# A change to a kernel

A Trainium2 kernel in Tile. Each change is traced through the code before it is run; then its result is given, and at the end why.

## The inputs

From the reference program:

~~~python
D_MODEL = 1024
BATCH = 1
SEQ = 256
DEPTH = 1
D_MIX = D_MODEL
LRU_WIDTH = D_MIX // 4
LRU_BLOCKS = 4
LRU_CONV = 4
LRU_C = 8.0
HG_HEADS = 4
HG_DK = 64
HG_DV = 64
HG_CHUNK = 64
ATT_HEADS = 8
ATT_HD = 64
MOBA_BLOCK = 256
MOBA_TOPK = 3
Q_BLOCK = 64
D_FF = 4 * D_MODEL
EPS = 1e-6
NEG = -1e30
TINY = 1e-30
SPLITS = (LRU_WIDTH, LRU_WIDTH,
          HG_HEADS * HG_DK, HG_HEADS * HG_DK, HG_HEADS * HG_DV, HG_HEADS * HG_DV,
          ATT_HEADS * ATT_HD, ATT_HEADS * ATT_HD, ATT_HEADS * ATT_HD)
D_IN = sum(SPLITS)
D_OUT_CAT = LRU_WIDTH + HG_HEADS * HG_DV + ATT_HEADS * ATT_HD
GLA_HEADS = 4
GLA_DK = 128
GLA_DV = 256
GLA_RANK = 16
GLA_TAU = 16.0
GLA_CHUNK = 64
GLA_QK = GLA_HEADS * GLA_DK
GLA_V = GLA_HEADS * GLA_DV
SGU_GROUPS = 8
SGU_CH = D_MODEL // SGU_GROUPS
SGU_W = SGU_GROUPS * SGU_CH
SGU_CHUNK = 128
PEER_HEADS = 8
PEER_NKEYS = 128
PEER_NEXP = PEER_NKEYS * PEER_NKEYS
PEER_DQ = 256
PEER_TOPK = 16
PEER_BLOCK = 128
IN_WIDTH = sum(IN_SIZES)
def setup_inputs(seed=0):
    out = dict(first_inputs(seed))
    for name, value in second_inputs(seed + 1).items():
        if name != "x":
            out[name + "_2"] = value
    return out
def setup_inputs(seed=0):
    import zlib
    import numpy as np
    out = dict(_drawn_inputs(seed))
    spreads = {}
    factors = {'lru_ba': 8.0,
     'lru_bx': 8.0,
     'hg_norm_w': 4.724,
     'lru_out_norm': 2.936,
     'b_ada_2': 4.011,
     'norm1_w_2': 8.0,
     'b_alpha_2': 8.0,
     'gla_norm_w_2': 8.0,
     'sgu_ln_w_2': 8.0,
     'sgu_ln_b_2': 8.0,
     'sgu_b_2': 8.0,
     'norm2_w_2': 8.0,
     'peer_w_q_2': 8.0,
     'peer_keys1_2': 8.0,
     'peer_keys2_2': 8.0,
     'peer_down_2': 8.0,
     'peer_up_2': 8.0,
     'final_norm_w_2': 2.818}
    for name, (base, spread) in spreads.items():
        noise = np.random.default_rng([zlib.crc32(name.encode()), seed]).standard_normal(out[name].shape)
        drawn = base * np.exp(spread * noise) if base else spread * noise
        out[name] = __import__('jax').numpy.asarray(drawn.astype(out[name].dtype))
    for name, factor in factors.items():
        out[name] = (out[name] * factor).astype(out[name].dtype)
    return out
~~~

## The kernel

This version passes the check below. Parts that the changes do not touch are left out, as marked.

~~~python
import math
from contextlib import ExitStack
import concourse.bass as bass
import concourse.tile as tile
from concourse import mybir
from concourse._compat import with_exitstack
F32 = mybir.dt.float32
F32R = mybir.dt.float32r
I32 = mybir.dt.int32
U32 = mybir.dt.uint32
AF = mybir.ActivationFunctionType
ALU = mybir.AluOpType
AX = mybir.AxisListType
PSUM = bass.MemoryType.PSUM
D = 1024
T = 256
P = 128
EPS = 1e-6
TINY = 1e-30
NPAIR = 64
NFIRST = 20
NSTORE = 44
# ... lines 23 to 31 left out
ROW = {"nf": 0, "glan": 1, "slw": 2, "slb": 3, "bg1": 4, "bg2": 5, "fn": 6}
@with_exitstack
def tile_kernel(ctx: ExitStack, tc: tile.TileContext, x, win, wout, ff1, ff2, wada, win2, walr, wout2, wq,
                down, up, gates, wau, sguw, keys, cols, rows, out):
    nc = tc.nc
    V, A, G, E, S = nc.vector, nc.scalar, nc.gpsimd, nc.tensor, nc.sync
    cp = ctx.enter_context(tc.tile_pool(name="cp", bufs=1))
    sp = ctx.enter_context(tc.tile_pool(name="sp", bufs=1))
    sm = ctx.enter_context(tc.tile_pool(name="sm", bufs=4))
# ... lines 41 to 43 left out
    def bank(name, tag="st"):
        return psm.tile([P, 512], F32, tag=tag, name=name)
    def work(name):
        return bank(name, "wk")
# ... lines 48 to 50 left out
    xpool = cx.enter_context(tc.tile_pool(name="xpool", bufs=1))
    xs = xpool.tile([P, 2, D], F32, name="xs")
    xr = x.rearrange("(a p) d -> p a d", p=P)
    for tt in range(2):
# ... lines 55 to 57 left out
    def col(name, i=0, n=1):
        o = COL[name][0] + i
        return colt[:, o:o + n]
    it = cp.tile([P, P], I32, name="it")
    G.iota(it, pattern=[[1, P]], base=0, channel_multiplier=0)
    isd = cp.tile([P, P], I32, name="isd")
    G.iota(isd, pattern=[[0, P]], base=0, channel_multiplier=1)
    xo = cp.tile([P, P], I32, name="xo")
    V.tensor_tensor(xo, it, isd, op=ALU.bitwise_xor)
    gt = cp.tile([P, P], F32, name="gt")
    V.tensor_tensor(gt, it, isd, op=ALU.is_gt)
    ident = cp.tile([P, P], F32, name="ident")
# ... lines 70 to 89 stand in the diff
            S.dma_start(raw, src)
        hi = sp.tile([P, 1024], F32R, name="whi", tag="whi", bufs=3)
# ... lines 92 to 97 stand in the diff
        hh, hl = h
        for k in range(8):
            E.matmul(po, wh[:, k], hh[:, k], start=(k == 0), stop=False)
            E.matmul(po, wh[:, k], hl[:, k], start=False, stop=False)
            E.matmul(po, wl[:, k], hh[:, k], start=False, stop=(k == 7))
    def mm_n(pos, w, h, k0, first, last):
        wh, wl = (a.rearrange("p (k n) -> p k n", k=2) for a in w)
        hh, hl = h
        for k in range(2):
            for tt in range(2):
                ts = slice(tt * P, (tt + 1) * P)
                f, l = first and k == 0, last and k == 1
                E.matmul(pos[tt], hh[:, k0 + k, ts], wh[:, k], start=f, stop=False)
                E.matmul(pos[tt], hh[:, k0 + k, ts], wl[:, k], start=False, stop=False)
                E.matmul(pos[tt], hl[:, k0 + k, ts], wh[:, k], start=False, stop=l)
    hhi = cp.tile([P, 8, T], F32R, name="hhi")
    hlo = cp.tile([P, 8, T], F32R, name="hlo")
    H = (hhi, hlo)
    def split(src, hi, lo, scale=None):
        if scale is None:
            A.activation(hi, src, AF.Copy)
            V.tensor_sub(lo, src, hi.bitcast(F32))
# ... lines 120 to 152 stand in the diff
                    split(pt[:, a], hhi[:, k], hlo[:, k], scale[:, k:k + 1])
                else:
                    tm = wp.tile([P, T], F32, name="tm", tag="tm", bufs=2)
                    V.tensor_scalar(tm, pt[:, a], scale[:, k:k + 1], shift[:, k:k + 1],
                                    op0=ALU.mult, op1=ALU.add)
                    split(tm, hhi[:, k], hlo[:, k])
    def last_n(px, srcs, ks, hs):
        ws = [tuple(a.rearrange("p (k n) -> p k n", k=2) for a in w) for w in srcs]
        hh, hl = hs
        for tt in range(2):
            ts = slice(tt * P, (tt + 1) * P)
            for n in range(2):
                wh, wl = ws[n]
                for k in range(2):
                    E.matmul(px[n][tt], hh[:, ks + k, ts], wh[:, k], start=False, stop=False)
                    E.matmul(px[n][tt], hh[:, ks + k, ts], wl[:, k], start=False, stop=False)
# ... lines 169 to 201 stand in the diff
        R = w1.tile([P, T], F32, name="R")
        A.activation(R, prr[:, 0:T], AF.Copy)
        RB = R[:, None, :].to_broadcast([P, 2, T])
# ... lines 205 to 211 left out
        bd = w1.tile([P, P], F32, name="bd")
        V.tensor_scalar(bd, xo, 64.0, None, op0=ALU.is_lt)
        rel = w1.tile([P, 3, P], F32, name="rel")
        for i, b in enumerate((0, P, 0)):
            G.iota(rel[:, i], pattern=[[-1, P]], base=b, channel_multiplier=1,
                   allow_small_or_imprecise_dtypes=True)
            if b == 0:
                G.affine_select(out=rel[:, i], in_=rel[:, i], pattern=[[-1, P]], compare_op=ALU.is_ge,
                                fill=3e32, base=0, channel_multiplier=1)
        cmask = w1.tile([P, 2 * T], F32, name="cmask")
        V.memset(cmask, 1.0)
        V.memset(cmask.rearrange("p (c i) -> p c i", i=64)[:, :, 0:1], 0.0)
# ... lines 224 to 230 stand in the diff
        lbr = w1.tile([P, 2], F32, name="lbr")
        V.reciprocal(lbr, lbe)
# ... lines 233 to 239 left out
        V.tensor_scalar(lbm, lbv, TINY, None, op0=ALU.max)
# ... lines 241 to 244 left out
        V.tensor_scalar(den, ab, 2.0, None, op0=ALU.add)
# ... lines 246 to 257 left out
        V.tensor_scalar(nl, col("lam", 0, 2), -1.0, 0.0, op0=ALU.mult, op1=ALU.max)
        m2sp = w1.tile([P, 2], F32, name="m2sp")
        V.scalar_tensor_tensor(m2sp, pl, 2.0, nl, op0=ALU.mult, op1=ALU.add)
# ... lines 261 to 269 stand in the diff
                mm_t(v[:, a], chunk(win[i + a]), H)
            return v
        zf = w1.tile([P, 2, T], F32, name="zf")
        V.tensor_tensor(zf, tpair(0, "pzf"), RB, op=ALU.mult)
        sf = w1.tile([P, 2, T], F32, name="sf")
# ... lines 275 to 280 stand in the diff
        A.activation(qs, zq, AF.Sigmoid)
        V.tensor_mul(qs, qs, zq)
# ... lines 283 to 292 left out
        qe = w1.tile([P, 2, T], F32, name="qe")
        G.tensor_tensor(qe, qs, eb, op=ALU.mult)
# ... lines 295 to 299 left out
        G.tensor_tensor(kd, kd, kT, op=ALU.mult)
# ... lines 301 to 341 left out
        G.tensor_scalar(gy, gy, 0.044715, 1.0, op0=ALU.mult, op1=ALU.add)
        G.tensor_tensor(gy, gy, yy, op=ALU.mult)
        A.activation(gy, gy, AF.Tanh, scale=math.sqrt(2.0 / math.pi))
        V.scalar_tensor_tensor(gy, gy, 1.0, yy, op0=ALU.add, op1=ALU.mult)
        th = w1.tile([P, 2, 2, T], F32, name="th")
        for w_ in range(2):
# ... lines 348 to 359 left out
        V.scalar_tensor_tensor(aa, t2, 1.0, rd, op0=ALU.add, op1=ALU.mult)
        V.memset(aa[:, 1, 0:1], 0.0)
        A.activation(t2, t2, AF.Sqrt, scale=-1.0)
# ... lines 363 to 369 left out
        V.scalar_tensor_tensor(hl_, hl_, 0.5, gy, op0=ALU.mult, op1=ALU.mult)
# ... lines 371 to 376 left out
        V.tensor_scalar(rl, pv[:, 0:T], 1.0 / T, EPS, op0=ALU.mult, op1=ALU.add)
        A.activation(rl, rl, AF.Sqrt)
        V.reciprocal(rl, rl)
        yhi = w1.tile([P, 8, T], F32R, name="yhi")
        ylo = w1.tile([P, 8, T], F32R, name="ylo")
# ... lines 382 to 389 stand in the diff
        for i in range(2):
            V.tensor_tensor(ka[:, 2 * i:2 * i + 2], tpair(16 + 2 * i, "zck"), RB, op=ALU.mult)
        asum = w1.tile([P, 2, 8], F32, name="asum")
        def att_s(h):
            e, hf = divmod(h, 2)
            r = slice(64 * hf, 64 * hf + 64)
            pc = bank("psc")[:, 0:384].rearrange("p (a l) -> p a l", a=3)
            E.matmul(pc[:, 0], qa[r, e, 0:P], ka[r, e, 0:P], start=True, stop=True)
            E.matmul(pc[:, 1:3], qa[r, e, P:T], ka[r, e, :], start=True, stop=True)
            sc = w1.tile([P, 3, P], F32, name="sc", tag="sc", bufs=3)
            V.scalar_tensor_tensor(sc, rel, -(2.0 ** -(h + 1)), pc, op0=ALU.mult, op1=ALU.add)
            mx = sm.tile([P, 2], F32, name="mx")
            V.tensor_reduce(mx[:, 0:1], sc[:, 0], axis=AX.X, op=ALU.max, negate=True)
# ... lines 403 to 408 stand in the diff
            pT = w1.tile([P, 3, P], F32, name="pT", tag="pT", bufs=8)
            if h % 2:
                V.tensor_copy(pT, pq)
            else:
                A.activation(pT, pq, AF.Copy)
            return pT
        def att_v(h, pT):
            hs = slice(h * 64, h * 64 + 64)
# ... lines 417 to 432 stand in the diff
        for tt in range(2):
            for e in range(2):
                E.transpose(pk[:, tt, e * P:e * P + P], kd[:, e, tt * P:tt * P + P], ident)
        V.tensor_copy(kdn, pk)
        po = work("po")
        pov = po.rearrange("p (a c) -> p a c", a=2)
        first = True
        for e in range(2):
            for tt in range(2):
                for hf in range(2):
                    h = 2 * e + hf
                    E.matmul(pov[:, tt, h * 64:h * 64 + 64], att[hf][:, 2 * e + tt], vb[:, tt, h * 64:h * 64 + 64],
# ... lines 445 to 468 stand in the diff
        V.tensor_reduce(ss8, o2, axis=AX.X, op=ALU.add)
        v8 = sm.tile([P, 8], F32, name="v8")
        V.tensor_scalar(v8, ss8, 1.0 / 64, EPS, op0=ALU.mult, op1=ALU.add)
        r8 = rsqrt(v8, 8)
# ... lines 473 to 475 left out
        pt = work("pyb").rearrange("p (a t) -> p a t", a=2)
        for e in range(2):
            for tt in range(2):
                E.transpose(pt[:, e, tt * P:tt * P + P], gb[:, tt, e * P:e * P + P], ident)
        split(pt, yhi[:, 2:4], ylo[:, 2:4], col("hgn"))
        pn = [acc("zcv0"), acc("zcv1")]
        for kp in range(4):
# ... lines 483 to 490 stand in the diff
        oa = w1.tile([P, 2, 512], F32, name="oa")
        for tt in range(2):
# ... lines 493 to 503 stand in the diff
            for a in range(2):
                j = 2 * i + a
                split(pt[:, a], yhi[:, 4 + j], ylo[:, 4 + j], col("aon", j))
        px = [[acc(f"px{n}{tt}") for tt in range(2)] for n in range(2)]
        for i, kp in enumerate((0, 1, 2)):
            for n in range(2):
                mm_n(px[n], chunk(wout[n, kp]), (yhi, ylo), 2 * kp, i == 0, False)
        last_n(px, [chunk(wout[n, 3]) for n in range(2)], 6, (yhi, ylo))
        for tt in range(2):
            for n in range(2):
                sl = xs[:, tt, n * 512:(n + 1) * 512]
                V.tensor_add(sl, sl, px[n][tt])
# ... lines 516 to 522 stand in the diff
    gate1 = row(w2, "bg1")
    gate2 = row(w2, "bg2")
    glan = row(w2, "glan")
    slw = row(w2, "slw")
    slb = row(w2, "slb")
    with ExitStack() as c1:
# ... lines 529 to 545 stand in the diff
                mm_t(po[:, a], chunk(ff1[2 * j + a]), H)
            u = wf.tile([P, 2, T], F32, name="u", tag="u", bufs=2)
            A.activation(u, po, AF.Relu)
# ... lines 549 to 553 left out
        def ff_b(j, u):
            if j == 15:
                last_n(px, [chunk(ff2[n, j]) for n in range(2)], 0, u)
                return
# ... lines 558 to 597 stand in the diff
    V.tensor_scalar(ge, xo, 64.0, None, op0=ALU.is_lt)
    cau = wn.tile([P, P], U32, name="cau")
    tge = wn.tile([P, P], F32, name="tge")
    V.tensor_tensor(tge, it, isd, op=ALU.is_ge)
    V.tensor_mul(cau, ge, tge)
    cm2 = wn.tile([P, D], F32, name="cm2")
    V.memset(cm2, 1.0)
# ... lines 605 to 611 stand in the diff
    S.dma_start(r3[:, :, 0:16], walr)
    plr = bank("plr")
    mm_t(plr[:, 0:T], chunk(None, raw), H)
    alr = wn.tile([16, T], F32, name="alr")
# ... lines 616 to 626 left out
    A.activation(nz, nz, AF.Ln, bias=1.0)
    V.scalar_tensor_tensor(zz, zz, 0.0, nz, op0=ALU.min, op1=ALU.subtract)
# ... lines 629 to 632 left out
    A.activation(eg, gc, AF.Exp, scale=1.0 / 16)
    en = nz
    A.activation(en, gc, AF.Exp, scale=-1.0 / 16)
# ... lines 636 to 639 left out
    A.activation(et, et, AF.Exp, scale=1.0 / 16)
# ... lines 641 to 653 left out
    def nat2(i, name):
        pn_ = [acc(name + "0"), acc(name + "1")]
        for kp in range(4):
            mm_n(pn_, chunk(win2[i + kp]), H, 2 * kp, kp == 0, kp == 3)
        return pn_
    vg = wn.tile([P, 2, D], F32, name="vg")
    for n in range(2):
        pn = nat2(8 + 4 * n, "zv")
        for tt in range(2):
            A.activation(vg[:, tt, n * 512:(n + 1) * 512], pn[tt], AF.Copy)
    ktn = wn.tile([P, 2, 512], F32, name="ktn")
    for tt in range(2):
# ... lines 666 to 671 left out
    for tt in range(2):
        pa = work("pga").rearrange("p (h t) -> p h t", h=4)
        ts = slice(tt * P, tt * P + P)
# ... lines 675 to 679 left out
    for c in range(3):
        tt, r = divmod(c, 2)
        rs = slice(64 * r, 64 * r + 64)
        for h in range(4):
            pd = bank("pgd")
            E.matmul(pd[:, 0:T], ktn[rs, tt, h * P:h * P + P], vg[rs, tt, h * T:h * T + T], start=True, stop=True)
            sn = wn.tile([P, T], F32, name="gs", tag=f"gs{c}{h}", bufs=1)
# ... lines 687 to 691 left out
    sv = wn.tile([P, 2, D], F32, name="sv")
    svs = sm.tile([P, 4], F32, name="svs")
    for n in range(2):
        pn = nat2(16 + 4 * n, "zsv")
        for tt in range(2):
            A.activation(sv[:, tt, n * 512:(n + 1) * 512], pn[tt], AF.Gelu, accum_out=svs[:, 2 * tt + n:2 * tt + n + 1])
    su = wn.tile([P, 2, D], F32, name="su")
    for n in range(2):
# ... lines 700 to 706 stand in the diff
    V.tensor_scalar(mu, mu, 1.0 / D, None, op0=ALU.mult)
    for tt in range(2):
# ... lines 709 to 749 stand in the diff
            o_ = og[h // 2][:, h % 2]
            vv = vg[:, tt, h * T:h * T + T]
            E.matmul(o_, aT[:, tt, h], vv, start=(h % 2 == 0), stop=False, skip_group_check=True)
            for r_ in range(2):
# ... lines 754 to 758 left out
        for h in range(4):
            junk = wn.tile([P, T], F32, name="jk", tag="jk", bufs=1)
            A.activation(junk, og[h // 2][:, h % 2], AF.Square, accum_out=s4[:, h:h + 1])
        V.tensor_scalar(s4, s4, 1.0 / T, EPS, op0=ALU.mult, op1=ALU.add)
# ... lines 763 to 782 stand in the diff
            V.tensor_tensor(rr[:, tt, sl], px[n][tt], gate1[:, sl], op=ALU.mult)
# ... lines 784 to 790 stand in the diff
    S.dma_start(xd, xs)
    S.dma_start(gd2, gate2[0:1, :])
# ... lines 793 to 800 left out
    G.iota(iof, pattern=[[1, P]], base=0, channel_multiplier=0, allow_small_or_imprecise_dtypes=True)
    def exp_a(j):
# ... lines 803 to 805 left out
        at_ = ap.tile([P, 2, T], F32, name="at_", tag="at", bufs=NSTORE)
        A.activation(at_, po_, AF.Gelu)
        return at_
    at = {}
# ... lines 810 to 816 stand in the diff
            for a in range(2):
                mm_t(po_[:, a], chunk(wq[2 * i + a]), H)
# ... lines 819 to 827 left out
        G.iota(iop, pattern=[[1, 50]], base=0, channel_multiplier=0, allow_small_or_imprecise_dtypes=True)
# ... lines 829 to 831 left out
        for tt in range(2):
            v16 = wt.tile([P, 16, 16], F32, name="v16", tag="v16", bufs=1)
            x16 = wt.tile([P, 16, 16], U32, name="x16", tag="x16", bufs=1)
            for hs in range(16):
                s_ = sco[tt][:, hs]
# ... lines 837 to 844 left out
            x4 = xf.rearrange("p (h s) k -> p h s k", s=2)
# ... lines 846 to 888 left out
            gg = wt.tile([P, 8, 16], F32, name="gg", tag="gg", bufs=1)
# ... lines 890 to 903 left out
    with ExitStack() as c3:
        wg = c3.enter_context(tc.tile_pool(name="wg", bufs=2))
        nxt = NFIRST
        ib = iof[:, None, :].to_broadcast([P, 4, P])
        for b in range(16):
            stg = wg.tile([P, P, 16], F32, name="stg")
            for q in range(4):
                t0 = b * 16 + q * 4
                sl = slice(t0, t0 + 4)
# ... lines 913 to 933 left out
    py = [[acc(f"py{n}{tt}") for tt in range(2)] for n in range(2)]
    with ExitStack() as c3:
# ... lines 936 to 938 left out
        def exp_b(j):
# ... lines 940 to 945 left out
            for a in range(2):
                V.tensor_tensor(pp[:, a].rearrange("p (b t) -> p b t", t=16),
                                at[j][:, a].rearrange("p (b t) -> p b t", t=16), grs[0][:, :, 2 * a8 + a], op=ALU.mult)
# ... lines 949 to 986 stand in the diff
    def pt(w):
        k, n = w.shape
        return w.reshape(8, P, n // P, P).transpose(2, 1, 0, 3).reshape(n // P, P, 1024)
    def pn(w):
# ... lines 991 to 1007 left out
    q, k, v, r, lr, su, sv, ga, gb = (w[:, o[i]:o[i + 1]] for i in range(9))
# ... lines 1009 to 1034 left out
def kernel(**inputs):
# ... lines 1036 to 1041 left out
    for name in _INS:
        v = packed[name]
        arrays[f"in_{name}_dram"] = v
        args.append(nc.dram_tensor(f"in_{name}_dram", v.shape, mybir.dt.from_np(v.dtype), kind="ExternalInput").ap())
    args.append(nc.dram_tensor("out_0_dram", (T, D), F32, kind="ExternalOutput").ap())
# ... lines 1047 to 1050 left out
~~~

## The check

Each version is built for the chip and then run in the instruction-level simulator with its race detector on. The run must end, and the outputs must be finite and agree with the reference within bounds. A version can fail by a data race, a semaphore race, a deadlock, NaN or inf, wrong values, a read of memory that it has not written, or a refusal by the build. The simulator fills memory that was never written with NaN and refuses most reads of bytes that still belong to an earlier tile. Tile gives a tile its slot at its first write; tiles of one tag take their slots in the order in which the code first writes them, while other ready work may be reordered; a deadlock over slots is found when the kernel is built.

## Change 1, to the kernel above

~~~diff
--- before.py
+++ after.py
@@ -70,20 +70,22 @@
     V.tensor_scalar(ident, xo, 0.0, None, op0=ALU.is_equal)
     ones = cp.tile([P, P], F32, name="ones")
     V.memset(ones, 1.0)
-    def rsqrt(v, n):
-        i = sm.tile([P, n], I32, name="rs_i", tag=f"rsi{n}")
+    def rsqrt(v, n, tag=""):
+        tag = f"{tag}{n}"
+        i = sm.tile([P, n], I32, name="rs_i", tag="rsi" + tag)
         V.tensor_scalar(i, v.bitcast(I32), 1, None, op0=ALU.logical_shift_right)
-        y = sm.tile([P, n], I32, name="rs_y", tag=f"rsy{n}")
+        y = sm.tile([P, n], I32, name="rs_y", tag="rsy" + tag)
         V.tensor_scalar(y, i, -1, 0x5F3759DF, op0=ALU.mult, op1=ALU.add)
         y = y.bitcast(F32)
         for _ in range(3):
-            a = sm.tile([P, n], F32, name="rs_a", tag=f"rsa{n}")
+            a = sm.tile([P, n], F32, name="rs_a", tag="rsa" + tag)
             V.tensor_mul(a, y, y)
             V.scalar_tensor_tensor(a, a, -0.5, v, op0=ALU.mult, op1=ALU.mult)
-            z = sm.tile([P, n], F32, name="rs_z", tag=f"rsz{n}")
+            z = sm.tile([P, n], F32, name="rs_z", tag="rsz" + tag)
             V.scalar_tensor_tensor(z, a, 1.5, y, op0=ALU.add, op1=ALU.mult)
             y = z
         return y
+    side = [None, 0]
     def chunk(src, raw=None):
         if raw is None:
             raw = sp.tile([P, 1024], F32, name="raw", tag="raw", bufs=4)
@@ -92,6 +94,9 @@
         A.activation(hi, raw, AF.Copy)
         lo = sp.tile([P, 1024], F32R, name="wlo", tag="wlo", bufs=3)
         V.tensor_sub(lo, raw, hi.bitcast(F32))
+        side[1] += 1
+        if side[0] is not None and side[1] % 2 == 0:
+            next(side[0], None)
         return hi, lo
     def mm_t(po, w, h, nk=8, fresh=True):
         wh, wl = (a.rearrange("p (k n) -> p k n", k=8) for a in w)
@@ -120,33 +125,32 @@
         else:
             A.activation(hi, src, AF.Identity, scale=scale)
             V.scalar_tensor_tensor(lo, src, scale, hi.bitcast(F32), op0=ALU.mult, op1=ALU.subtract)
-    def rstd_of(src, wp, n=D, both=False):
-        ss = sm.tile([P, 2], F32, name="ss")
-        for tt in range(2):
-            if both:
-                junk = wp.tile([P, n], F32, name="junk", tag=f"junk{tt}", bufs=1)
-            else:
-                junk = wp.tile([P, n], F32, name="junk", tag="junk", bufs=1)
-            if tt == 0 or not both:
-                A.activation(junk, src[:, tt], AF.Square, accum_out=ss[:, tt:tt + 1])
-            else:
-                V.scalar_tensor_tensor(junk, src[:, tt], 1.0, src[:, tt], op0=ALU.mult, op1=ALU.mult,
-                                       accum_out=ss[:, tt:tt + 1])
-        v = sm.tile([P, 2], F32, name="var")
-        V.tensor_scalar(v, ss, 1.0 / n, EPS, op0=ALU.mult, op1=ALU.add)
-        return rsqrt(v, 2)
+    def sumsq(eng, src, junk, out_):
+        if eng is A:
+            A.activation(junk, src, AF.Square, accum_out=out_)
+        else:
+            V.scalar_tensor_tensor(junk, src, 1.0, src, op0=ALU.mult, op1=ALU.mult, accum_out=out_)
+    def rstd_of(src, wp, n=D, engs=(A, A), tags=None):
+        r = []
+        for tt in range(2):
+            ss = sm.tile([P, 1], F32, name="ss")
+            junk = wp.tile([P, n], F32, name="junk", tag=tags[tt] if tags else f"junk{engs[tt] is A}", bufs=1)
+            sumsq(engs[tt], src[:, tt], junk, ss)
+            V.tensor_scalar(ss, ss, 1.0 / n, EPS, op0=ALU.mult, op1=ALU.add)
+            r.append(rsqrt(ss, 1, f"r{tt}"))
+        return r
     def norm_to_T(src, wp, scale, shift=None, r=None):
         xn = src
         if r is not None:
             xn = wp.tile([P, 2, D], F32, name="xn", tag="xn", bufs=1)
-            A.activation(xn[:, 0], src[:, 0], AF.Identity, scale=r[:, 0:1])
-            V.tensor_scalar(xn[:, 1], src[:, 1], r[:, 1:2], None, op0=ALU.mult)
+            A.activation(xn[:, 0], src[:, 0], AF.Identity, scale=r[0])
+            V.tensor_scalar(xn[:, 1], src[:, 1], r[1], None, op0=ALU.mult)
+        pts = [(bank if k2 % 2 else work)("ptr").rearrange("p (a t) -> p a t", a=2) for k2 in range(4)]
+        for tt in range(2):
+            for k in range(8):
+                E.transpose(pts[k // 2][:, k % 2, tt * P:(tt + 1) * P], xn[:, tt, k * P:(k + 1) * P], ident)
         for k2 in range(4):
-            pt = (bank if k2 % 2 else work)("ptr").rearrange("p (a t) -> p a t", a=2)
-            for a in range(2):
-                for tt in range(2):
-                    E.transpose(pt[:, a, tt * P:(tt + 1) * P],
-                                xn[:, tt, (2 * k2 + a) * P:(2 * k2 + a + 1) * P], ident)
+            pt = pts[k2]
             for a in range(2):
                 k = 2 * k2 + a
                 if shift is None:
@@ -169,33 +173,38 @@
                     E.matmul(px[n][tt], hl[:, ks + k, ts], wh[:, k], start=False, stop=(k == 1))
     modc = cp.tile([P, 48], F32, name="modc")
     silc = cp.tile([P, 8], F32, name="silc")
-    def ada(n, dst=None):
-        am = w2.tile([P, 512], F32, name="am", tag="am", bufs=2)
-        for kp in range(4):
-            raw = sp.tile([P, 1024], F32, name="rawa", tag="raw", bufs=4)
-            S.dma_start(raw, wada[n, kp])
-            for k in range(2):
-                w = raw[:, k * 512:(k + 1) * 512]
-                s = silc[:, 2 * kp + k:2 * kp + k + 1]
-                if kp + k == 0:
-                    V.tensor_scalar(am, w, s, None, op0=ALU.mult)
-                else:
-                    V.scalar_tensor_tensor(am, w, s, am, op0=ALU.mult, op1=ALU.add)
-        po = work("ada")
-        if dst is None:
-            for j in range(4):
-                E.matmul(po[:, j:j + 1], am[:, j * P:(j + 1) * P], ones[:, 0:1], start=True, stop=True)
-            V.tensor_add(modc[:, n * 4:n * 4 + 4], po[:, 0:4], col("bada", n * 4, 4))
-        else:
-            E.matmul(po, ones, am, start=True, stop=True)
-            V.tensor_add(dst, po, dst)
+    def ada_steps():
+        for n in range(12):
+            am = w2.tile([P, 512], F32, name="am", tag="am", bufs=2)
+            for kp in range(4):
+                raw = sp.tile([P, 1024], F32, name="rawa", tag="raw", bufs=4)
+                S.dma_start(raw, wada[n, kp])
+                for k in range(2):
+                    w = raw[:, k * 512:(k + 1) * 512]
+                    s = silc[:, 2 * kp + k:2 * kp + k + 1]
+                    if kp + k == 0:
+                        V.tensor_scalar(am, w, s, None, op0=ALU.mult)
+                    else:
+                        V.scalar_tensor_tensor(am, w, s, am, op0=ALU.mult, op1=ALU.add)
+                if kp < 3:
+                    yield
+            po = work("ada")
+            if n in (4, 5, 10, 11):
+                dst = (gate1 if n < 6 else gate2)[:, n % 2 * 512:n % 2 * 512 + 512]
+                E.matmul(po, ones, am, start=True, stop=True)
+                V.tensor_add(dst, po, dst)
+            else:
+                for j in range(4):
+                    E.matmul(po[:, j:j + 1], am[:, j * P:(j + 1) * P], ones[:, 0:1], start=True, stop=True)
+                V.tensor_add(modc[:, n * 4:n * 4 + 4], po[:, 0:4], col("bada", n * 4, 4))
+            yield
     with ExitStack() as c1:
         w1 = c1.enter_context(tc.tile_pool(name="w1", bufs=1))
         norm_to_T(xs, w1, col("norm_mix", 0, 8))
-        r1 = rstd_of(xs, w1)
+        r1 = rstd_of(xs, w1, engs=(V, V), tags=("qa", "ka"))
         dg = w1.tile([P, 2, P], F32, name="dg")
         for tt in range(2):
-            V.tensor_scalar(dg[:, tt], ident, r1[:, tt:tt + 1], None, op0=ALU.mult)
+            V.tensor_scalar(dg[:, tt], ident, r1[tt], None, op0=ALU.mult)
         prr = bank("prr")
         for tt in range(2):
             E.matmul(prr[:, tt * P:tt * P + P], ones, dg[:, tt], start=True, stop=True)
@@ -224,7 +233,7 @@
         gw = w1.tile([P, 4, P], F32, name="gw")
         G.memset(gw, 0.0)
         for b in range(2):
-            A.dma_start(gw[64 * b:64 * b + 64, :, 64 * b:64 * b + 64], gates[64 * b:64 * b + 64])
+            G.dma_start(gw[64 * b:64 * b + 64, :, 64 * b:64 * b + 64], gates[64 * b:64 * b + 64])
         lbe = w1.tile([P, 2], F32, name="lbe")
         V.tensor_sub(lbe, col("lb", 0, 2), col("lb", 0, 2))
         A.activation(lbe, lbe, AF.Exp)
@@ -261,9 +270,6 @@
         V.tensor_scalar(m2sp, m2sp, -2.0, None, op0=ALU.mult)
         hb = w1.tile([P, 4], F32, name="hb")
         V.tensor_scalar(hb, col("ba", 0, 4), 0.5, None, op0=ALU.mult)
-        sg = w1.tile([P, 8], F32, name="sg")
-        A.activation(sg, col("c", 0, 8), AF.Sigmoid)
-        V.tensor_mul(silc, sg, col("c", 0, 8))
         def tpair(i, name):
             v = acc(name).rearrange("p (a t) -> p a t", a=2)
             for a in range(2):
@@ -275,6 +281,9 @@
         A.activation(sf, zf, AF.Sigmoid)
         kT = w1.tile([P, 2, T], F32, name="kT")
         A.activation(kT, zf, AF.Sigmoid, scale=-1.0)
+        sg = w1.tile([P, 8], F32, name="sg")
+        tc.keep_in_program_order(A.activation(sg, col("c", 0, 8), AF.Sigmoid))
+        V.tensor_mul(silc, sg, col("c", 0, 8))
         zq = w1.tile([P, 2, T], F32, name="zq")
         V.tensor_tensor(zq, tpair(2, "pzq"), RB, op=ALU.mult)
         qs = zf
@@ -382,8 +391,8 @@
         for e in range(2):
             V.scalar_tensor_tensor(s3[:, e], hl_[:, e], col("lon", e), rl, op0=ALU.mult, op1=ALU.mult)
         split(s3, yhi[:, 0:2], ylo[:, 0:2])
-        qa = w1.tile([P, 4, T], F32, name="qa")
-        ka = w1.tile([P, 4, T], F32, name="ka")
+        qa = w1.tile([P, 4, T], F32, name="qa", tag="qa")
+        ka = w1.tile([P, 4, T], F32, name="ka", tag="ka")
         for i in range(2):
             V.scalar_tensor_tensor(qa[:, 2 * i:2 * i + 2], tpair(12 + 2 * i, "zcq"), 0.125, RB, op0=ALU.mult,
                                    op1=ALU.mult)
@@ -403,6 +412,8 @@
             V.tensor_reduce(mx[:, 1:2], sc[:, 1:3], axis=AX.XY, op=ALU.max, negate=True)
             A.activation(sc[:, 0], sc[:, 0], AF.Exp, bias=mx[:, 0:1], accum_out=asum[:, 0, h:h + 1])
             A.activation(sc[:, 1:3], sc[:, 1:3], AF.Exp, bias=mx[:, 1:2], accum_out=asum[:, 1, h:h + 1])
+            return sc
+        def att_t(h, sc):
             pq = bank("ppt")[:, 0:384].rearrange("p (a l) -> p a l", a=3)
             for i in range(3):
                 E.transpose(pq[:, i], sc[:, i], ident)
@@ -417,16 +428,20 @@
             E.matmul(pav[0][:, hs], pT[:, 0], va[:, 0, hs], start=True, stop=True)
             E.matmul(pav[1][:, hs], pT[:, 1], va[:, 0, hs], start=True, stop=False)
             E.matmul(pav[1][:, hs], pT[:, 2], va[:, 1, hs], start=False, stop=True)
-        pTs = [att_s(h) for h in range(8)]
+        scs, pTs = [att_s(0), att_s(1)], []
+        for h in range(8):
+            pTs.append(att_t(h, scs[h]))
+            if h < 6:
+                scs.append(att_s(h + 2))
         pn = [acc("zbi0"), acc("zbi1")]
         for kp in range(4):
             mm_n(pn, chunk(win[4 + kp]), H, 2 * kp, kp == 0, kp == 3)
         vb = w1.tile([P, 2, T], F32, name="vb")
         gb = w1.tile([P, 2, T], F32, name="gb")
         for tt in range(2):
-            A.activation(vb[:, tt], pn[tt][:, 0:T], AF.Identity, scale=r1[:, tt:tt + 1])
-            A.activation(gb[:, tt], pn[tt][:, T:2 * T], AF.Sigmoid, scale=r1[:, tt:tt + 1])
-            V.scalar_tensor_tensor(gb[:, tt], pn[tt][:, T:2 * T], r1[:, tt:tt + 1], gb[:, tt], op0=ALU.mult,
+            A.activation(vb[:, tt], pn[tt][:, 0:T], AF.Identity, scale=r1[tt])
+            A.activation(gb[:, tt], pn[tt][:, T:2 * T], AF.Sigmoid, scale=r1[tt])
+            V.scalar_tensor_tensor(gb[:, tt], pn[tt][:, T:2 * T], r1[tt], gb[:, tt], op0=ALU.mult,
                                    op1=ALU.mult)
         kdn = w1.tile([P, 2, T], F32, name="kdn")
         pk = work("pk").rearrange("p (a c) -> p a c", a=2)
@@ -445,24 +460,31 @@
                              start=first, stop=False, skip_group_check=True)
                     first = False
         eb4 = eb.rearrange("p a (c i) -> p a c i", i=64)
-        st = [None, None]
-        for c in range(4):
+        sn = [None] * 6
+        for cs in ((0, 2), (1,)):
+            pd = work("pd")
+            for i, c in enumerate(cs):
+                rs = slice(64 * (c % 2), 64 * (c % 2) + 64)
+                for e in range(2):
+                    q = 2 * i + e
+                    E.matmul(pd[:, q * P:q * P + P], kdn[rs, c // 2, e * P:e * P + P], vb[rs, c // 2, e * P:e * P + P],
+                             start=True, stop=True)
+            m = 2 * len(cs)
+            s_ = w1.tile([P, m, P], F32, name=f"sn{cs[0]}")
+            V.tensor_tensor(s_, pd[:, 0:m * P].rearrange("p (q n) -> p q n", q=m),
+                            bd[:, None, :].to_broadcast([P, m, P]), op=ALU.mult)
+            for q in range(m):
+                sn[2 * cs[q // 2] + q % 2] = s_[:, q]
+        for c in (1, 2):
+            for e in range(2):
+                V.scalar_tensor_tensor(sn[2 * c + e], sn[2 * c - 2 + e], eb4[:, e, c, 63:64], sn[2 * c + e],
+                                       op0=ALU.mult, op1=ALU.add)
+        for c in range(1, 4):
             tt, r = divmod(c, 2)
             rs = slice(64 * r, 64 * r + 64)
-            if c:
-                for e in range(2):
-                    E.matmul(pov[rs, tt, e * P:e * P + P], qe[:, e, c * 64:c * 64 + 64], st[e], start=False,
-                             stop=(c == 3 and e == 1), skip_group_check=True)
-            if c < 3:
-                for e in range(2):
-                    pd = work("pd")
-                    E.matmul(pd[:, 0:P], kdn[rs, tt, e * P:e * P + P], vb[rs, tt, e * P:e * P + P],
-                             start=True, stop=True)
-                    sn = w1.tile([P, P], F32, name="sn", tag=f"sn{e}", bufs=2)
-                    V.tensor_mul(sn, pd[:, 0:P], bd)
-                    if c:
-                        V.scalar_tensor_tensor(sn, st[e], eb4[:, e, c, 63:64], sn, op0=ALU.mult, op1=ALU.add)
-                    st[e] = sn
+            for e in range(2):
+                E.matmul(pov[rs, tt, e * P:e * P + P], qe[:, e, c * 64:c * 64 + 64], sn[2 * c - 2 + e], start=False,
+                         stop=(c == 3 and e == 1), skip_group_check=True)
         o2 = w1.tile([P, 8, 64], F32, name="o2")
         A.activation(o2, po.rearrange("p (h e) -> p h e", h=8), AF.Square)
         ss8 = sm.tile([P, 8], F32, name="ss8")
@@ -483,8 +505,8 @@
             mm_n(pn, chunk(win[20 + kp]), H, 2 * kp, kp == 0, kp == 3)
         va = w1.tile([P, 2, 512], F32, name="va")
         for tt in range(2):
-            A.activation(va[:, tt], pn[tt], AF.Identity, scale=r1[:, tt:tt + 1])
-        pav = [work("pav0"), work("pav1")]
+            A.activation(va[:, tt], pn[tt], AF.Identity, scale=r1[tt])
+        pav = [bank("pav0"), bank("pav1")]
         for h in range(8):
             att_v(h, pTs[h])
         V.reciprocal(asum, asum)
@@ -493,11 +515,11 @@
             V.tensor_tensor(oa[:, tt].rearrange("p (h e) -> p h e", h=8),
                             pav[tt].rearrange("p (h e) -> p h e", h=8),
                             asum[:, tt, :, None].to_broadcast([P, 8, 64]), op=ALU.mult)
-        r = rstd_of(oa, w1, 512)
-        for tt in range(2):
-            V.tensor_scalar(oa[:, tt], oa[:, tt], r[:, tt:tt + 1], None, op0=ALU.mult)
+        r = rstd_of(oa, w1, 512, (A, V), ("qa", "ka"))
+        for tt in range(2):
+            V.tensor_scalar(oa[:, tt], oa[:, tt], r[tt], None, op0=ALU.mult)
         for i in range(2):
-            pt = bank("pyc").rearrange("p (a t) -> p a t", a=2)
+            pt = work("pyc").rearrange("p (a t) -> p a t", a=2)
             for a in range(2):
                 for tt in range(2):
                     E.transpose(pt[:, a, tt * P:tt * P + P], oa[:, tt, (2 * i + a) * P:(2 * i + a + 1) * P], ident)
@@ -516,7 +538,7 @@
     def row(pool, name):
         r_ = pool.tile([P, D], F32, name=f"row_{name}")
         i = ROW[name]
-        A.dma_start(r_, rows[i:i + 1, :].to_broadcast([P, D]))
+        G.dma_start(r_, rows[i:i + 1, :].to_broadcast([P, D]))
         return r_
     c2 = ExitStack()
     w2 = c2.enter_context(tc.tile_pool(name="w2", bufs=1))
@@ -529,17 +551,11 @@
         wf = c1.enter_context(tc.tile_pool(name="wf", bufs=1))
         nf = row(wf, "nf")
         norm_to_T(xs, wf, col("norm_mlp", 0, 8))
-        rm = rstd_of(xs, wf)
-        rm2 = sm.tile([P, 2], F32, name="rm2", bufs=1)
-        V.tensor_mul(rm2, rm, rm)
+        rm2 = []
+        for tt, rm in enumerate(rstd_of(xs, wf)):
+            rm2.append(sm.tile([P, 1], F32, name=f"rm2{tt}", bufs=1))
+            V.tensor_mul(rm2[tt], rm, rm)
         px = [[acc(f"pf{n}{tt}") for tt in range(2)] for n in range(2)]
-        def ada_n(n):
-            g_ = None
-            if n in (4, 5):
-                g_ = gate1[:, (n - 4) * 512:(n - 3) * 512]
-            if n in (10, 11):
-                g_ = gate2[:, (n - 10) * 512:(n - 9) * 512]
-            ada(n, g_)
         def ff_a(j):
             po = bank("pff").rearrange("p (a t) -> p a t", a=2)
             for a in range(2):
@@ -558,40 +574,36 @@
             for n in range(2):
                 mm_n(px[n], chunk(ff2[n, j]), u, 0, j == 0, False)
         us = [ff_a(0)]
+        side[0] = ada_steps()
         for j in range(16):
             if j < 15:
                 us.append(ff_a(j + 1))
-            if j % 2 and j < 13:
-                ada_n(j // 2)
             ff_b(j, us[j])
-        ssa = sm.tile([P, 2], F32, name="ssa")
-        ssb = sm.tile([P, 2], F32, name="ssb")
+        rf, rfn = [], []
         for tt in range(2):
             for n in range(2):
                 sl = xs[:, tt, n * 512:(n + 1) * 512]
-                V.scalar_tensor_tensor(sl, px[n][tt], rm2[:, tt:tt + 1], sl, op0=ALU.mult, op1=ALU.add)
+                V.scalar_tensor_tensor(sl, px[n][tt], rm2[tt], sl, op0=ALU.mult, op1=ALU.add)
+            va = sm.tile([P, 1], F32, name="va")
+            vb_ = sm.tile([P, 1], F32, name="vb_")
             junk = wf.tile([P, D], F32, name="junk2", tag="junk2", bufs=2)
-            A.activation(junk, xs[:, tt], AF.Square, accum_out=ssa[:, tt:tt + 1])
+            A.activation(junk, xs[:, tt], AF.Square, accum_out=va)
             V.tensor_mul(xs[:, tt], xs[:, tt], nf)
             junk = wf.tile([P, D], F32, name="junk2", tag="junk2", bufs=2)
-            A.activation(junk, xs[:, tt], AF.Square, accum_out=ssb[:, tt:tt + 1])
-        V.tensor_scalar(ssa, ssa, 1.0 / D, EPS, op0=ALU.mult, op1=ALU.add)
-        rf = rsqrt(ssa, 2)
-        V.tensor_mul(ssb, ssb, rf)
-        V.tensor_mul(ssb, ssb, rf)
-        V.tensor_scalar(ssb, ssb, 1.0 / D, EPS, op0=ALU.mult, op1=ALU.add)
-        rn = rsqrt(ssb, 2)
-        rfn = sm.tile([P, 2], F32, name="rfn", bufs=1)
-        V.tensor_mul(rfn, rf, rn)
-        rf_ = sm.tile([P, 2], F32, name="rf_", bufs=1)
-        V.tensor_copy(rf_, rf)
+            A.activation(junk, xs[:, tt], AF.Square, accum_out=vb_)
+            V.tensor_scalar(va, va, 1.0 / D, EPS, op0=ALU.mult, op1=ALU.add)
+            ve = sm.tile([P, 1], F32, name="ve")
+            V.tensor_scalar(ve, va, EPS, None, op0=ALU.mult)
+            V.scalar_tensor_tensor(vb_, vb_, 1.0 / D, ve, op0=ALU.mult, op1=ALU.add)
+            rfn.append(rsqrt(vb_, 1, f"n{tt}"))
+            rf.append(rsqrt(va, 1, f"f{tt}"))
     sc1 = cp.tile([P, 8], F32, name="sc1")
     V.scalar_tensor_tensor(sc1, modc[:, 8:16], 1.0, col("n1", 0, 8), op0=ALU.add, op1=ALU.mult)
     wn = c2.enter_context(tc.tile_pool(name="wn", bufs=1))
     wau_t = wn.tile([16, 512], F32, name="wau_t")
-    A.dma_start(wau_t, wau)
+    G.dma_start(wau_t, wau)
     sguw_t = wn.tile([P, 8, P], F32, name="sguw_t")
-    A.dma_start(sguw_t, sguw)
+    G.dma_start(sguw_t, sguw)
     G.affine_select(out=sguw_t, in_=sguw_t, pattern=[[0, 8], [1, P]], compare_op=ALU.is_ge, fill=0.0, base=0,
                     channel_multiplier=-1)
     ge = wn.tile([P, P], F32, name="ge")
@@ -605,7 +617,7 @@
     V.memset(cm2.rearrange("p (c i) -> p c i", i=64)[:, :, 0:1], 0.0)
     norm_to_T(xs, wn, sc1, modc[:, 0:8], rfn)
     for tt in range(2):
-        A.activation(xs[:, tt], xs[:, tt], AF.Identity, scale=rf_[:, tt:tt + 1])
+        A.activation(xs[:, tt], xs[:, tt], AF.Identity, scale=rf[tt])
     raw = sp.tile([P, 1024], F32, name="rawl", tag="raw", bufs=4)
     r3 = raw.rearrange("p (k n) -> p k n", k=8)
     G.memset(raw, 0.0)
@@ -700,7 +712,6 @@
         pn = nat2(24 + 4 * n, "zsu")
         for tt in range(2):
             A.activation(su[:, tt, n * 512:(n + 1) * 512], pn[tt], AF.Gelu)
-        ada_n(6 + n)
     mu = sm.tile([P, 2], F32, name="mu")
     sv4 = svs.rearrange("p (a b) -> p a b", a=2)
     V.tensor_tensor(mu, sv4[:, :, 0], sv4[:, :, 1], op=ALU.add)
@@ -709,41 +720,9 @@
         V.tensor_scalar(sv[:, tt], sv[:, tt], mu[:, tt:tt + 1], None, op0=ALU.subtract)
     r = rstd_of(sv, wn)
     for tt in range(2):
-        V.scalar_tensor_tensor(sv[:, tt], sv[:, tt], r[:, tt:tt + 1], slw, op0=ALU.mult, op1=ALU.mult)
+        V.scalar_tensor_tensor(sv[:, tt], sv[:, tt], r[tt], slw, op0=ALU.mult, op1=ALU.mult)
         G.tensor_tensor(sv[:, tt], sv[:, tt], slb, op=ALU.add)
-    rr = wn.tile([P, 2, D], F32, name="rr")
-    for n in range(2):
-        sl = slice(n * 512, (n + 1) * 512)
-        pn = nat2(32 + 4 * n, "zr")
-        for tt in range(2):
-            A.activation(rr[:, tt, sl], pn[tt], AF.Sigmoid)
-            V.tensor_tensor(rr[:, tt, sl], rr[:, tt, sl], pn[tt], op=ALU.mult)
-            G.tensor_tensor(rr[:, tt, sl], rr[:, tt, sl], glan[:, sl], op=ALU.mult)
-        ada_n(8 + n)
-    tg = wn.tile([P, 2, 512], F32, name="tg")
-    for n in range(2):
-        sl = slice(n * 512, (n + 1) * 512)
-        pn = nat2(40 + 4 * n, "zga")
-        for tt in range(2):
-            A.activation(tg[:, tt], pn[tt], AF.Sigmoid)
-            G.tensor_tensor(rr[:, tt, sl], rr[:, tt, sl], tg[:, tt], op=ALU.mult)
-        ada_n(10 + n)
-    for n in range(2):
-        sl = slice(n * 512, (n + 1) * 512)
-        pn = nat2(48 + 4 * n, "zgb")
-        for tt in range(2):
-            A.activation(tg[:, tt], pn[tt], AF.Sigmoid)
-            G.tensor_tensor(su[:, tt, sl], su[:, tt, sl], tg[:, tt], op=ALU.mult)
-    for tt in range(2):
-        for g4 in range(2):
-            ps = bank("psg").rearrange("p (g c) -> p g c", g=4)
-            for g in range(4):
-                gg = g4 * 4 + g
-                E.matmul(ps[:, g], sguw_t[:, gg], sv[:, tt, gg * P:gg * P + P], start=True, stop=True)
-            for g in range(4):
-                gg = g4 * 4 + g
-                s_ = su[:, tt, gg * P:gg * P + P]
-                V.scalar_tensor_tensor(s_, ps[:, g], col("sgub", gg), s_, op0=ALU.add, op1=ALU.mult)
+    on = wn.tile([P, 2, D], F32, name="on", tag="xn", bufs=1)
     for tt in range(2):
         og = [f(f"og{i}").rearrange("p (h e) -> p h e", h=2) for i, f in enumerate((bank, work))]
         for h in range(4):
@@ -763,20 +742,53 @@
         r4 = rsqrt(s4, 4)
         for h in range(4):
             sl = slice(h * T, h * T + T)
-            V.scalar_tensor_tensor(rr[:, tt, sl], og[h // 2][:, h % 2], r4[:, h:h + 1], rr[:, tt, sl],
+            V.scalar_tensor_tensor(on[:, tt, sl], og[h // 2][:, h % 2], r4[:, h:h + 1], glan[:, sl],
                                    op0=ALU.mult, op1=ALU.mult)
-        V.tensor_add(rr[:, tt], rr[:, tt], su[:, tt])
-    for k2 in range(4):
-        pt = bank("pmt").rearrange("p (a t) -> p a t", a=2)
-        for a in range(2):
+    for tt in range(2):
+        for g4 in range(2):
+            ps = bank("psg").rearrange("p (g c) -> p g c", g=4)
+            for g in range(4):
+                gg = g4 * 4 + g
+                E.matmul(ps[:, g], sguw_t[:, gg], sv[:, tt, gg * P:gg * P + P], start=True, stop=True)
+            for g in range(4):
+                gg = g4 * 4 + g
+                s_ = su[:, tt, gg * P:gg * P + P]
+                V.scalar_tensor_tensor(s_, ps[:, g], col("sgub", gg), s_, op0=ALU.add, op1=ALU.mult)
+    rr = wn.tile([P, 2, D], F32, name="rr")
+    for n in range(2):
+        sl = slice(n * 512, (n + 1) * 512)
+        pn = nat2(32 + 4 * n, "zr")
+        for tt in range(2):
+            A.activation(rr[:, tt, sl], pn[tt], AF.Sigmoid)
+            V.tensor_tensor(rr[:, tt, sl], rr[:, tt, sl], pn[tt], op=ALU.mult)
+            G.tensor_tensor(rr[:, tt, sl], rr[:, tt, sl], on[:, tt, sl], op=ALU.mult)
+    tg = wn.tile([P, 2, 512], F32, name="tg")
+    for n in range(2):
+        sl = slice(n * 512, (n + 1) * 512)
+        pn = nat2(40 + 4 * n, "zga")
+        for tt in range(2):
+            A.activation(tg[:, tt], pn[tt], AF.Sigmoid)
+            G.tensor_tensor(rr[:, tt, sl], rr[:, tt, sl], tg[:, tt], op=ALU.mult)
+    mhi = wn.tile([P, 8, T], F32R, name="mhi", tag="sv")
+    mlo = wn.tile([P, 8, T], F32R, name="mlo", tag="vg")
+    for n in range(2):
+        sl = slice(n * 512, (n + 1) * 512)
+        pn = nat2(48 + 4 * n, "zgb")
+        for tt in range(2):
+            A.activation(tg[:, tt], pn[tt], AF.Sigmoid)
+            V.tensor_mul(tg[:, tt], su[:, tt, sl], tg[:, tt])
+            V.tensor_add(rr[:, tt, sl], rr[:, tt, sl], tg[:, tt])
+        for k2 in (2 * n, 2 * n + 1):
+            pt = bank("pmt").rearrange("p (a t) -> p a t", a=2)
             for tt in range(2):
-                E.transpose(pt[:, a, tt * P:tt * P + P], rr[:, tt, (2 * k2 + a) * P:(2 * k2 + a + 1) * P], ident)
-        split(pt, hhi[:, 2 * k2:2 * k2 + 2], hlo[:, 2 * k2:2 * k2 + 2])
+                for a in range(2):
+                    E.transpose(pt[:, a, tt * P:tt * P + P], rr[:, tt, (2 * k2 + a) * P:(2 * k2 + a + 1) * P], ident)
+            split(pt, mhi[:, 2 * k2:2 * k2 + 2], mlo[:, 2 * k2:2 * k2 + 2])
     px = [[acc(f"pw{n}{tt}") for tt in range(2)] for n in range(2)]
     for kp in range(3):
         for n in range(2):
-            mm_n(px[n], chunk(wout2[n, kp]), H, 2 * kp, kp == 0, False)
-    last_n(px, [chunk(wout2[n, 3]) for n in range(2)], 6, H)
+            mm_n(px[n], chunk(wout2[n, kp]), (mhi, mlo), 2 * kp, kp == 0, False)
+    last_n(px, [chunk(wout2[n, 3]) for n in range(2)], 6, (mhi, mlo))
     for tt in range(2):
         for n in range(2):
             sl = slice(n * 512, (n + 1) * 512)
@@ -784,7 +796,7 @@
             V.tensor_add(xs[:, tt, sl], xs[:, tt, sl], rr[:, tt, sl])
     sc2 = cp.tile([P, 8], F32, name="sc2")
     V.scalar_tensor_tensor(sc2, modc[:, 32:40], 1.0, col("n2", 0, 8), op0=ALU.add, op1=ALU.mult)
-    norm_to_T(xs, wn, sc2, modc[:, 24:32], rstd_of(xs, wn, both=True))
+    norm_to_T(xs, wn, sc2, modc[:, 24:32], rstd_of(xs, wn, engs=(A, V)))
     xd = dp.tile([P, 2, D], F32, name="xd")
     gd2 = dp.tile([1, D], F32, name="gd2")
     gd = dp.tile([16, P, P * 16], F32, name="gd")
@@ -810,7 +822,7 @@
     with ExitStack() as c3:
         wt = c3.enter_context(tc.tile_pool(name="wt", bufs=1))
         kt = wt.tile([P, 2, P], F32, name="kt")
-        A.dma_start(kt, keys)
+        G.dma_start(kt, keys)
         sco = [wt.tile([P, 16, P], F32, name=f"sco{tt}") for tt in range(2)]
         for i in range(8):
             po_ = acc("pqq").rearrange("p (a t) -> p a t", a=2)
@@ -949,38 +961,54 @@
             ph = wg.tile([P, 2, T], F32R, name="ph")
             pl_ = wg.tile([P, 2, T], F32R, name="pl_")
             split(pp, ph, pl_)
-            for a in range(2):
-                wh, wl = chunk(up[2 * j + a])
-                for tt in range(2):
-                    ts = slice(tt * P, tt * P + P)
-                    for (x_, w_) in ((ph, wh), (ph, wl), (pl_, wh)):
-                        for n in range(2):
-                            E.matmul(py[n][tt], x_[:, a, ts], w_[:, n * 512:(n + 1) * 512],
-                                     start=(j == 0 and a == 0 and x_ is ph and w_ is wh),
-                                     stop=(j == NPAIR - 1 and a == 1 and x_ is pl_))
+            ws = [chunk(up[2 * j + a]) for a in range(2)]
+            order = [(a, tt) for a in range(2) for tt in range(2)]
+            if j == NPAIR - 1:
+                order = [(a, tt) for tt in range(2) for a in range(2)]
+            for a, tt in order:
+                ts = slice(tt * P, tt * P + P)
+                wh, wl = ws[a]
+                for (x_, w_) in ((ph, wh), (ph, wl), (pl_, wh)):
+                    for n in range(2):
+                        E.matmul(py[n][tt], x_[:, a, ts], w_[:, n * 512:(n + 1) * 512],
+                                 start=(j == 0 and a == 0 and x_ is ph and w_ is wh),
+                                 stop=(j == NPAIR - 1 and a == 1 and x_ is pl_))
+        def half(name, src):
+            t_ = ap.tile([P, 512], F32, name=name, tag="at", bufs=NSTORE)
+            G.dma_start(t_, src)
+            return t_
         for j in range(NPAIR):
             if nxt < NPAIR:
                 at[nxt] = exp_a(nxt)
                 nxt += 1
+                if nxt == NPAIR:
+                    i = ROW["fn"]
+                    sl = [slice(0, 512), slice(512, 1024)]
+                    x4 = [[half(f"x4{tt}{n}", xd[:, tt, sl[n]]) for n in range(2)] for tt in range(2)]
+                    g2 = [half(f"g2{n}", gd2[0:1, sl[n]].to_broadcast([P, 512])) for n in range(2)]
+                    fn = [half(f"fn{n}", rows[i:i + 1, sl[n]].to_broadcast([P, 512])) for n in range(2)]
             exp_b(j)
-    with ExitStack() as c3:
-        we = c3.enter_context(tc.tile_pool(name="we", bufs=1))
-        fn = row(we, "fn")
-        xs = we.tile([P, 2, D], F32, name="xs5")
-        S.dma_start(xs, xd)
-        gate2 = we.tile([P, D], F32, name="gate2e")
-        A.dma_start(gate2, gd2[0:1, :].to_broadcast([P, D]))
-        yt = we.tile([P, 2, D], F32, name="yt")
-        for tt in range(2):
+        orr = out.rearrange("(a p) d -> p a d", p=P)
+        for tt in range(2):
+            ssq = sm.tile([P, 2], F32, name="ssq")
+            ws = []
             for n in range(2):
-                sl = slice(n * 512, (n + 1) * 512)
-                V.tensor_tensor(yt[:, tt, sl], py[n][tt], gate2[:, sl], op=ALU.mult)
-                V.tensor_add(xs[:, tt, sl], xs[:, tt, sl], yt[:, tt, sl])
-        r = rstd_of(xs, we, both=True)
-        orr = out.rearrange("(a p) d -> p a d", p=P)
-        for tt in range(2):
-            V.scalar_tensor_tensor(yt[:, tt], xs[:, tt], r[:, tt:tt + 1], fn, op0=ALU.mult, op1=ALU.mult)
-            S.dma_start(orr[:, tt], yt[:, tt])
+                w = ap.tile([P, 512], F32, name="w", tag="at", bufs=NSTORE)
+                V.tensor_tensor(w, py[n][tt], g2[n], op=ALU.mult)
+                V.tensor_add(x4[tt][n], x4[tt][n], w)
+                sumsq(A, x4[tt][n], w, ssq[:, n:n + 1])
+            for n in range(2):
+                w = ap.tile([P, 512], F32, name="w2", tag="at", bufs=NSTORE)
+                V.tensor_mul(w, x4[tt][n], fn[n])
+                ws.append(w)
+            ss = sm.tile([P, 1], F32, name="sse")
+            V.tensor_add(ss, ssq[:, 0:1], ssq[:, 1:2])
+            V.tensor_scalar(ss, ss, 1.0 / D, EPS, op0=ALU.mult, op1=ALU.add)
+            r = rsqrt(ss, 1, f"e{tt}")
+            A.activation(ws[0], ws[0], AF.Identity, scale=r)
+            S.dma_start(orr[:, tt, 0:512], ws[0])
+            V.tensor_scalar(ws[1], ws[1], r, None, op0=ALU.mult)
+            S.dma_start(orr[:, tt, 512:1024], ws[1])
 def _pack(inputs):
     import numpy as np
     g = {k: np.asarray(v) for k, v in inputs.items()}
~~~

### Trace

1. The hunks in order.
- `rsqrt` gains a tag suffix; `side` holds a generator.
- `chunk` advances the generator on every second call.
- `rstd_of` works per `tt` on [P,1] tiles; `norm_to_T` opens four PSUM tiles, two of "wk" and two of "st", and transposes `tt`-major.
- `ada` becomes `ada_steps`, 12 values of `n`, 4 steps each; it uses tags "raw", "am", "wk" and writes `modc`, `gate1`, `gate2`.
- `r1` junk moves to tags "qa" and "ka"; several DMAs move from ScalarE to GpSimd; `sg`/`silc` move later.
- `att_s` is split from `att_t`; the `sn` recurrence is batched; `pav` and `pyc` swap PSUM tags.
- The FF loop starts the generator; `rf`/`rfn` are reformulated; all `ada_n` calls go.
- The GLA output goes to `on` (tag "xn"); `mhi`/`mlo` take tags "sv"/"vg".
- `exp_b` loads both chunks first; the epilogue moves into tag "at".

2. Pacing of the generator against the read of `modc[:, 0:16]`. Each `n` costs 4 `next` calls, one per two chunks, so 8 chunks. After `side[0] = ada_steps()` the loop issues 15 `ff_a` and 16 `ff_b`, two chunks each: 62 chunks, 31 calls. That completes n=0..6 (28 calls) and runs n=7 to kp=2. `sc1` reads `modc[:, 8:16]` (n=2,3) and the shift reads `modc[:, 0:8]` (n=0,1): all written. `silc` is written inside the earlier `w1` block, before any step.

3. The remaining steps. 17 calls are left, 34 chunks. Printed chunk calls before the `sc2` line: `plr` 1, `zv` 8, `zsv` 8, `zsu` 8, `zr` 8, `zga` 8, `zgb` 8, `wout2` 8, in total 57. `sc2` needs n=8,9, the shift `modc[:, 24:32]` n=6,7 and `gate2` n=10,11; the generator ends by `zga` at the latest, while `w2` is open. Later `next` calls return None. `gate1` halves: n=4 gives `4 % 2 * 512` = 0, n=5 gives 512; n=10, 11 likewise.

4. Does the generator's `work("ada")` meet live "wk" tiles? It runs only inside `chunk`. The `og` loop now holds a "wk" tile and its printed lines call no chunk; lines 754 to 758 are left out. `po` is read by a `tensor_add` in the same step, so it is released without later instructions. The "raw" tile of a step is consumed by two VectorE ops before the yield. `am` spans four steps with `bufs=2`; am(n+2) needs only the matmul of n, issued earlier.

5. `norm_to_T`. TensorE order for tt=0: k=0,1 into pts[0] (wk), k=2,3 into pts[1] (st), k=4,5 into pts[2] (wk), k=6,7 into pts[3] (st). pts[0] is read only after tt=1, so in the order written two "wk" and two "st" slots are live together. The removed line `pav = [work("pav0"), work("pav1")]` interleaved writes over heads into both tiles, so "wk" likely has at least 2 slots. The FF phase holds four `acc` tiles, which leaves 4 of 8 banks. The "st" count is in lines left out; 2 fits this budget. At each call no earlier "wk" or "st" tile has a reader placed after the call. In the order written, `pav = [bank("pav0"), bank("pav1")]` takes two "st" slots as well.

6. Lifetimes in `sm` (`bufs=4`). `r1[tt]` is the third tile of tag "rszr0"/"rszr1". Its last read is `A.activation(va[:, tt], pn[tt], AF.Identity, scale=r1[tt])`. The next `rstd_of(oa, ...)` allocates tiles 4, 5, 6; with 4 slots tile 4 takes the free one, and tiles 5 and 6 take slots of the dead iterates. All of it follows the `va` lines. `rf` and `rfn` have their own tags "f", "n". `vb_` and `va` are [P,1] with two tiles per tag.

7. Tags "qa"/"ka", `bufs` 1, 1024 fp32 per partition. Order: junk, `qa`, junk. The first junk has no reader and is released after its write; the second, 512 wide, waits for the last `att_s(7)` matmul, which precedes it. `V.scalar_tensor_tensor(..., accum_out=out_)` writes `ss` on VectorE with SBUF operands starting at partition 0.

8. Attention pipeline, "sc" `bufs=3`. Order: s0, s1, t0, s2, t1, s3, and so on to t5, s7, t6, t7. At most two `sc` tiles wait for a transpose. `psc` is released by the VectorE op that forms `sc`. `pT` has 8 slots for 8 heads.

9. The `sn` batch. cs=(0,2): both chunks have `c % 2` = 0, rows 0:64, q=0..3, one row tile in one bank. cs=(1,): rows 64:128 in a second `pd`. The two row tiles never share a bank. Indices: q=0,1 give sn[0], sn[1]; q=2,3 give sn[4], sn[5]; the second pass gives sn[2], sn[3]. `po` holds one "wk" slot, so the second `pd` waits for the `tensor_tensor` on the first, which needs nothing later. Each `start=True` clears bits in `pd` only and nothing accumulates there. The recurrence c=1 then c=2 gives sn[2c+e] = sn[2c-2+e]·decay + sn[2c+e], and chunk c reads sn[2c-2+e], the old `st[e]`.

10. `rfn`. Old: rf·rsqrt(b·rf² + EPS) with b the mean square and rf² = 1/va. This equals rsqrt(b + EPS·va), which `ve` and `vb_` form. `xs` is scaled by `rf[tt]` after `norm_to_T` has copied into `xn`.

11. `on`, `mhi`, `mlo`. Each is 2048 four-byte elements, as are `xn`, `sv`, `vg`. `on` follows the first `xn`, whose transposes are earlier; the last `xn` follows the `zr` reads of `on`. `sv` is last read by the `psg` matmuls and `vg` by the `og` matmuls, both before `zgb`. `H` stays intact for `nat2(48 + 4 * n)`, since `split` now writes `mhi`/`mlo`. The result is silu(zr)·on·σ(ga) + su·σ(gb), the same product reordered. `rr` is overwritten by the `gate1` product only after its transposes.

12. `exp_b`. Two "whi"/"wlo" tiles live of 3. For j=0 the order (0,0), (0,1), (1,0), (1,1) puts `start` on the first matmul of each `py[n][tt]`.

13. Tag "at", 44 slots. `nxt` on entry is set in lines left out; NPAIR − NFIRST = 44 = NSTORE suggests about 44 tiles are stored. The eight `half` tiles are placed after `exp_a(63)` and before `exp_b(j)`. With entry value m, that trip is j = 63 − m and m+1 tiles are live, so m ≤ 43. For m near 43 the halves wait for at[j] through at[j+7] to be released. These DMAs sit on the GpSimd queue; the printed `exp_b` lines use SyncE, ScalarE, VectorE and TensorE. A GpSimd instruction or an "at" write in lines 940 to 945 cannot be checked. The `w` tiles come after all `exp_b`. [P,512] equals [P,2,T] in bytes.

14. GpSimd DMAs. All are plain SBUF-destination copies, no PSUM, no transpose; broadcast sources repeat, which the Trainium skill, "DMA: Bandwidth & Descriptors", allows, and dim 0 is 128 or 64 or 16. `xd` and `gd2` are pool tiles written before. `tc.keep_in_program_order` is a builder call on which the Trainium skill does not say anything.

15. Weighing. No printed line yields a certain fault. The possible ones rest on unseen lines: a slot deadlock on "at" or "st", then a build refusal for space or from the new call. The riskiest new access is `mhi` taking the slot of `sv`, closed by the `psg` loop now standing before `nat2(48 + 4 * n, "zgb")`. The forecast is a pass.

Verdict before the run: it passes the check (chance of passing: 66 in 100).

### Result

The version passed the check.

## Why change 1 passed

A near version failed with a data race:

~~~text
PsumBankConflict: PSUM bank conflict (core 0): PE WRITE(pd_1228) and the earlier PE WRITE(pd_1228) both use PSUM bank 4, partitions 0-31, and nothing orders them: the earlier instruction is PE instruction #568 and engine PE is only synchronized with PE instructions through #556. PSUM collision: two Tensor Engine matmuls from different row tiles (stationary operands at SBUF partitions 0 and 64, tiling mode 64x128) write the same PSUM bank quadrant (partitions 0-127 and 0-127) without ordering. The PE array runs different row tiles of one tiling mode concurrently; on trn2 this is NRT error 1004 (PSUM_COLLISION) at 4 or more fp32 columns per matmul and silently wrong sums at 1-2 columns.
[cut]
~~~

From that version to this one:

~~~diff
--- before.py
+++ after.py
@@ -461,6 +461,6 @@
                     first = False
         eb4 = eb.rearrange("p a (c i) -> p a c i", i=64)
-        sn = []
-        for cs in ((0, 1), (2,)):
+        sn = [None] * 6
+        for cs in ((0, 2), (1,)):
             pd = work("pd")
             for i, c in enumerate(cs):
@@ -474,5 +474,6 @@
             V.tensor_tensor(s_, pd[:, 0:m * P].rearrange("p (q n) -> p q n", q=m),
                             bd[:, None, :].to_broadcast([P, m, P]), op=ALU.mult)
-            sn += [s_[:, q] for q in range(m)]
+            for q in range(m):
+                sn[2 * cs[q // 2] + q % 2] = s_[:, q]
         for c in (1, 2):
             for e in range(2):
~~~

The most fragile place is the batched `pd` matmuls. Each takes `kdn[rs, ...]` as stationary operand with `rs = slice(64 * (c % 2), 64 * (c % 2) + 64)`, so the parity of `c` picks the row tile. The rule is in the Trainium skill, "PSUM — Partial Sum Buffer": different row tiles may not access one PSUM bank at the same time, and software must order them. The message states the same rule.

The near version had `for cs in ((0, 1), (2,))`. One `pd` then took chunk 0 (partitions 0 to 63) and chunk 1 (64 to 127), four matmuls with no wait between them. That matches "PE WRITE(pd_1228)" on both sides, bank 4, stationary operands at partitions 0 and 64. Disjoint columns `q * P` do not help.

`for cs in ((0, 2), (1,))` puts only even chunks in the first `pd` and chunk 1 in a second tile. If that tile reuses the bank, it waits for the `V.tensor_tensor(s_, pd...)` read, which follows the earlier matmuls. `sn[2 * cs[q // 2] + q % 2]` restores the order: slots 0, 1, 4, 5, then 2, 3.

The original kernel was protected by a fresh `pd = work("pd")` per matmul. A chip run: not run.

The trace in hindsight. The forecast was right; step 9 decided it by checking `c % 2` per `pd`.

Step 9: "The two row tiles never share a bank" contradicts its own wait; a reused "wk" slot is the same bank, ordered by the VectorE read.

Step 3: "ends by `zga` at the latest" holds; 1+8+8+8+8 = 33 printed chunks precede `zga`, the 34th is its first chunk, and left-out chunk calls could only end the generator sooner.

Step 6 names the tags wrongly: `rsqrt` appends `n`, so they are "rszr01" and "rszr11"; its slot argument rests on printed lines and holds.

Step 13 says that `nxt` is set in left-out lines; `nxt = NFIRST` is printed, and only its advance before the `j` loop is left out. Its "so m ≤ 43" does not follow, since one more tile could wait for a release just as it lets the halves wait.

Steps 2, 4, 5 and 13 rested on left-out lines (the end of `ff_a`, the `og` loop, slot counts, the advance of `nxt`). The pass settles the "st", "wk" and "at" deadlock doubts, the space doubt and `keep_in_program_order`. Step 15 named `mhi` riskiest; the near run points to `pd`.

To carry over. When several matmuls are batched into one PSUM tile, list the start partition of each stationary operand; matmuls of one tiling mode from different row tiles that write the same PSUM bank quadrant need separate tiles, or a wait or an explicit drain between them, even on disjoint columns.
